# A change to a kernel

A Trainium2 kernel in Tile for eight cores. Each change is traced through the code before it is run; then its result is given, and at the end why.

## The inputs

From the reference program:

~~~python
D_MODEL = 1024
BATCH = 1
SEQ = 512
DEPTH = 2
GRID_W = 64
CTX_LEN = 256
N_MIXERS = 2
N_RWKV = (DEPTH + 1) // 2
N_GLA = DEPTH // 2
NORM_EPS = 1e-6
RWKV_HEAD = 64
RWKV_HEADS = D_MODEL // RWKV_HEAD
DECAY_LORA = 64
ICLR_LORA = 64
GATE_LORA = 128
RWKV_GN_EPS = 64e-5
GLA_HEADS = 4
GLA_QK = D_MODEL // 2
GLA_DK = GLA_QK // GLA_HEADS
GLA_DV = D_MODEL // GLA_HEADS
GLA_GATE_RANK = 16
GLA_GATE_NORM = 16.0
GLA_CHUNK = 64
GLA_CONV_CH = 2 * GLA_QK + D_MODEL
GLA_IN = GLA_CONV_CH + D_MODEL + 2 * GLA_GATE_RANK
CONV_K = 3
PEER_HEADS = 8
N_KEYS = 128
N_EXPERTS = N_KEYS * N_KEYS
PEER_QDIM = 256
PEER_TOPK = 16
PEER_BLOCK = 128
kernel_name = "hybrid_rwkv7_gla_peer_dit"
~~~

The reference program's inputs, by name, type and shape, before any split over the cores:

~~~text
x: bfloat16 [1, 512, 1024]
c: bfloat16 [1, 1024]
ctx: bfloat16 [1, 256, 1024]
c_ctx: bfloat16 [1024]
ada_w: bfloat16 [2, 1024, 6144]
ada_b: bfloat16 [2, 6144]
norm_mix: bfloat16 [2, 1024]
norm_ffn: bfloat16 [2, 1024]
rw_mix: bfloat16 [1, 6, 1024]
rw_w_rkv: bfloat16 [1, 3, 1024, 1024]
rw_w0: bfloat16 [1, 2, 1024]
rw_w1: bfloat16 [1, 2, 1024, 64]
rw_w2: bfloat16 [1, 2, 64, 1024]
rw_a0: bfloat16 [1, 2, 1024]
rw_a1: bfloat16 [1, 2, 1024, 64]
rw_a2: bfloat16 [1, 2, 64, 1024]
rw_g1: bfloat16 [1, 1024, 128]
rw_g2: bfloat16 [1, 128, 1024]
rw_k_k: bfloat16 [1, 1024]
rw_k_a: bfloat16 [1, 1024]
rw_r_k: bfloat16 [1, 16, 64]
rw_ln_w: bfloat16 [1, 1024]
rw_ln_b: bfloat16 [1, 1024]
rw_w_o: bfloat16 [1, 1024, 1024]
gla_w_in: bfloat16 [1, 1024, 3104]
gla_conv: bfloat16 [1, 3, 3, 1, 2048]
gla_gk_up: bfloat16 [1, 2, 16, 512]
gla_gk_b: bfloat16 [1, 2, 512]
gla_head_norm: bfloat16 [1, 256]
gla_w_o: bfloat16 [1, 1024, 1024]
peer_wq: bfloat16 [2, 1024, 2048]
peer_keys: bfloat16 [2, 8, 2, 128, 128]
peer_u: bfloat16 [2, 16384, 1024]
peer_v: bfloat16 [2, 16384, 1024]
final_norm: bfloat16 [1024]
~~~

## The kernel

This version passes the check below. Parts that the changes do not touch are left out, as marked.

~~~python
import concourse.bass as bass
import concourse.tile as tile
from concourse import mybir
F = mybir.dt
ACT = mybir.ActivationFunctionType
ALU = mybir.AluOpType
AX = mybir.AxisListType
GRP = [list(range(8))]
ALL8 = ("core_a", "core_b", "hbm")
KB = 1024
def input_shard_spec():
    return {
# ... lines 13 to 32 left out
class K:
    def __init__(self, tc, ins, outs, big, per, psp):
        self.tc, self.nc, self.ins, self.outs = tc, tc.nc, ins, outs
        self.big, self.per, self.psp = big, per, psp
        self.n = 0
        self.cc = 0
    def b(self, name, shape, dt, off):
        self.n += 1
        return self.big.tile(shape, dt, name=f"{name}_{self.n}", offset=int(off * KB))
    def p(self, name, shape, dt):
        self.n += 1
        return self.per.tile(shape, dt, name=f"{name}_{self.n}")
    def hold(self, off, kb, dep, eng):
        t = self.b("hold", [128, int(kb * 256)], F.float32, off)
        (eng.copy if eng is self.nc.scalar else eng.tensor_copy)(t[0:1, 0:1], dep)
    def ps(self, shape, dt=F.float32):
        self.n += 1
        return self.psp.tile(shape, dt, name=f"ps_{self.n}", tag="ps")
    def dump(self, name, ap, shape, dt):
        if DBG:
            d = self.nc.dram_tensor(name, shape, dt)
            self.nc.sync.dma_start(d.ap() if hasattr(d, "ap") and callable(d.ap) else d[tuple(slice(None) for _ in shape)], ap)
    def gather(self, dst, src, pat):
        tc = self.tc
        with tc.collective(replica_groups=GRP, shared_outs=[dst], sems=1) as cc:
            inc = cc.remote_dma_broadcast_einops(dst, src, remote_sem=cc.sems[0], repeat=pat)
            cc.wait_inc(cc.sems[0], inc, acquire=[dst])
    def a2a(self, dst, src, pat):
        tc = self.tc
        with tc.collective(replica_groups=GRP, shared_outs=[dst], sems=1) as cc:
            inc = cc.remote_dma_broadcast_einops(dst, src, remote_sem=cc.sems[0], rearrange=pat)
            cc.wait_inc(cc.sems[0], inc, acquire=[dst])
    def rsqrt(self, y, x, t, iters=2):
# ... lines 66 to 68 left out
        for _ in range(iters):
# ... lines 70 to 72 left out
    def rstd_cols(self, x, n, off, sc):
        nc = self.nc
        ps = self.ps([128, n])
        for w in range(2):
            sq = self.b("sq", [128, 4, n], F.bfloat16, off + w * n / 128)
# ... lines 78 to 86 left out
    def consts(self):
# ... lines 88 to 90 left out
        g.affine_select(idf[:], idf[:], [[-1, 128]], ALU.not_equal, 1.0, base=0, channel_multiplier=1)
        self.idh = self.p("idh", [128, 128], F.float16)
        v.tensor_copy(self.idh[:], idf[:])
        self.idb = self.p("idb", [128, 128], F.bfloat16)
# ... lines 95 to 97 left out
        self.ones_b = self.p("ones_b", [128, 128], F.bfloat16)
        v.memset(self.ones_b[:], 1.0)
        self.fi = self.p("fi", [128, 128], F.int32)
        g.iota(self.fi[:], [[1, 128]], base=0, channel_multiplier=0)
# ... lines 102 to 113 left out
    def vectors(self):
        nc, I = self.nc, self.ins
        e = nc.sync
        rows = lambda ap: ap.rearrange("(k p) -> k p", p=128)
        self.Wa = self.b("vrows_a", [32, 128], F.bfloat16, 172)
        e.dma_start(self.Wa[0:8, :], rows(I["c"][0]))
        e.dma_start(self.Wa[8:16, :], rows(I["c_ctx"][:]))
# ... lines 121 to 131 stand in the diff
        for r, nm in ((0, "rw_k_k"), (1, "rw_k_a"), (3, "rw_ln_w"), (4, "rw_ln_b")):
            e.dma_start(M[r:r + 1, :], I[nm][:, :])
        e.dma_start(M[2:3, :], I["rw_r_k"][:, :, :].rearrange("a h k -> a (h k)"))
        e.dma_start(M[5:7, :], I["rw_w0"][0])
        e.dma_start(M[7:9, :], I["rw_a0"][0])
    def turn_rows(self, dst, src, n):
        pt = self.ps([128, 128], F.bfloat16)
        self.nc.tensor.transpose(pt[:, 0:n], src[:], self.idb[0:n, 0:n])
        self.nc.vector.tensor_copy(dst, pt[:, 0:n])
    def vectors2(self):
        nc = self.nc
        self.vt = self.p("vt", [128, 104], F.float32)
        self.mt = self.p("mt", [128, 21], F.float32)
        self.turn_rows(self.vt[:, 0:32], self.Wa, 32)
        th = self.p("th", [128, 16], F.float32)
        nc.scalar.activation(th[:], self.vt[:, 0:16], ACT.Tanh, scale=0.5)
        nc.vector.tensor_scalar(th[:], th[:], 0.5, 0.5, ALU.mult, ALU.add)
        self.sc = self.p("sc", [128, 8, 2], F.float16)
        nc.vector.tensor_tensor(self.sc[:].rearrange("p k s -> p s k"), th[:].rearrange("p (s k) -> p s k", s=2),
                                self.vt[:, 0:16].rearrange("p (s k) -> p s k", s=2), ALU.mult)
        self.turn_rows(self.mt[:, 9:21], self.Ma, 12)
# ... lines 153 to 159 stand in the diff
        aw = self.b("adaw", [128, 8, 768], F.bfloat16, off)
        for h in range(4):
            self.nc.sync.dma_start(aw[:, 2 * h:2 * h + 2], self.ins["ada_w"][l, 256 * h:256 * h + 256].rearrange("(k p) e -> p k e", p=128))
        return aw
    def ada_mul(self, l, aw):
        nc = self.nc
        ps = self.ps([128, 12])
# ... lines 167 to 169 left out
        mine = self.mine if l == 0 else self.p("modm", [128, 6, 2], F.float32)
        mine = mine[:, 0:12].rearrange("p (j s) -> p j s", s=2) if l == 0 else mine[:]
        nc.vector.tensor_tensor(mine, ps[:].rearrange("p (j s) -> p j s", s=2),
                                self.mt[:, 9 + 6 * l:15 + 6 * l].unsqueeze(2).to_broadcast([128, 6, 2]), ALU.add)
        mod = self.p("mod", [128, 8, 12], F.float32)
        if l == 0:
            both = self.b("modlora", [128, 8, 204], F.float32, 57)
            self.gather(both[:], self.mine[:], "R p f -> S p R f")
            self.lora1 = both[:, :, 12:204].bitcast(F.bfloat16)
            nc.vector.tensor_copy(mod[:], both[:, :, 0:12])
        else:
            self.gather(mod[:], mine.rearrange("p j s -> p (j s)"), "R p f -> S p R f")
        self.mod[l] = mod[:].rearrange("p r (j s) -> p (r j) s", s=2)
    def modAB(self, l, kind, gcol):
# ... lines 184 to 186 left out
        nc.vector.scalar_tensor_tensor(A[:], m[:, 8 * kind + 8:8 * kind + 16, :], 1.0,
                                       self.vt[:, gcol:gcol + 8].unsqueeze(2).to_broadcast([128, 8, 2]), ALU.add, ALU.mult)
        return A, m[:, 8 * kind:8 * kind + 8, :]
    def load_x(self):
        nc, I = self.nc, self.ins
        pid = nc.sync.partition_id()
        xr = self.xr = self.b("xrows", [100, 1024], F.bfloat16, 168)
        x, c = I["x"][0], I["ctx"][0]
# ... lines 195 to 202 left out
    def stage_in(self):
        nc, v = self.nc, self.nc.vector
        ps = self.ps([128, 8, 128], F.bfloat16)
# ... lines 206 to 209 left out
    def stage_in2(self):
# ... lines 211 to 213 left out
        nc.scalar.copy(xT[:, :, 0:64], xP[:, :, 1:65])
        nc.scalar.copy(xT[:, :, 64:96], xP[:, :, 67:99])
        xn = self.b("xn", [128, 8, 100], F.float32, 42)
        v.tensor_tensor(xn[:], xP[:], rs[:].unsqueeze(1).to_broadcast([128, 8, 100]), ALU.mult)
        self.xn = xn
    def w_rkv(self, j, wts, hs=(0, 1)):
        ws = wts.setdefault(j, [])
        for h in hs:
            w = self.b(f"wrkv{j}{h}", [128, 4, 1024], F.bfloat16, 64 + 16 * j + 8 * h)
            self.nc.sync.dma_start(w[:], self.ins["rw_w_rkv"][0, j, 512 * h:512 * h + 512].rearrange("(k p) e -> p k e", p=128))
            ws.append(w)
    def project0(self, wts):
# ... lines 226 to 229 left out
        for s, (lo, hi) in enumerate(((0, 66), (66, 100))):
            n = hi - lo
            e = nc.gpsimd if s else v
            e.tensor_tensor(hP[:, :, lo:hi], xn[:, :, lo:hi], A[:, :, s:s + 1].to_broadcast([128, 8, n]), ALU.mult)
            e.tensor_tensor(hP[:, :, lo:hi], hP[:, :, lo:hi], B[:, :, s:s + 1].to_broadcast([128, 8, n]), ALU.add)
# ... lines 235 to 239 left out
        for (o, n, c0) in ((0, 64, 1), (64, 32, 67)):
            nc.scalar.copy(hc[:, :, o:o + n], hP[:, :, c0:c0 + n])
# ... lines 242 to 244 left out
        for j in (1, 4, 5, 2, 0, 3):
            t = self.b(f"xj{j}", [128, 8, 96], F.float16, 151 + 1.5 * j if j else 36)
            e = nc.gpsimd if j == 3 else v
            e.tensor_tensor(t[:], xh[:], self.mur[:, 8 * j:8 * j + 8, :], ALU.mult)
            e.tensor_tensor(t[:], t[:], hc[:], ALU.add)
            xj[j] = t
        hid = self.b("hid", [128, 3, 96], F.float16, 112)
        lw = self.lora1
        ps = self.ps([128, 3, 96])
        for q, j in enumerate((1, 4, 5)):
            for k in range(8):
                nc.tensor.matmul(ps[:, q, :], lhsT=lw[:, k, q * 128:q * 128 + 128], rhs=xj[j][:, k, :], start=k == 0, stop=k == 7)
        nc.scalar.activation(hid[:, 0, :], ps[:, 0, :], ACT.Tanh)
        nc.scalar.copy(hid[:, 1, :], ps[:, 1, :])
# ... lines 259 to 267 stand in the diff
        def proj(q, j):
            for half in range(2):
                ps = self.ps([128, 4, 96])
                for s in range(4):
                    S = 4 * half + s
                    for k in range(8):
                        nc.tensor.matmul(ps[:, s, :], lhsT=wts[q][k // 4][:, k % 4, S * 128:S * 128 + 128], rhs=xj[j][:, k, :], start=k == 0, stop=k == 7)
# ... lines 275 to 285 stand in the diff
        g.iota(pi[:], [[0, 128]], base=0, channel_multiplier=1)
        self.mk, self.mg = [], []
        xo = self.xo = self.b("xo", [128, 128], F.int32, 182.5)
        v.tensor_tensor(xo[:], pi[:], self.fi[:], ALU.bitwise_xor)
        for d in range(2):
# ... lines 291 to 295 left out
            self.mk.append(m)
        for d in range(2):
            m = self.p(f"mg{d}", [128, 128], F.uint16)
            v.scalar_tensor_tensor(m[:], xo[:], 64.0, self.mk[d][:, 1, :], ALU.is_lt, ALU.mult)
# ... lines 300 to 309 stand in the diff
            lv = self.b(f"lvl{d}", [128, 7, 128], F.float16, 16 + 1.75 * d)
            m = self.b(f"lvm{d}", [128, 128], F.float16, 183 + 0.25 * d)
            v.tensor_copy(m[:], self.mk[1 - d][:, 0, :])
            bc = lambda t: t[:].unsqueeze(1).to_broadcast([128, 7, 128])
            v.tensor_tensor(lv[:], df[:], bc(m), ALU.mult)
            v.tensor_tensor(lv[:], lv[:], bc(self.idh), ALU.add)
            self.lvl.append(lv)
    def rwkv_consts(self):
        nc, v, g = self.nc, self.nc.vector, self.nc.gpsimd
        self.rst = self.b("rst", [128, 768], F.float32, 21.5)
        g.memset(self.rst[:], 1.0)
        g.memset(self.rst[:].rearrange("p (a b) -> p a b", a=6)[:, :, 0:1], 0.0)
# ... lines 322 to 328 stand in the diff
        self.bdr = self.p("hselr", [128, 2], F.float32r)
        v.tensor_copy(self.bdr[:], self.bd[:])
        bt = self.p("bdx", [128, 6, 12], F.float32)
        g.memset(bt[:], 0.0)
        for i in range(6):
            g.tensor_copy(bt[:, i, 2 * i:2 * i + 2], self.bd[:])
        self.E = self.b("E", [12, 6, 128], F.float32r, 24.5)
        for q in range(2):
            ps = self.ps([128, 4, 128])
# ... lines 338 to 350 stand in the diff
        o = dst.rearrange("p (q e t) -> p e q t", e=2, t=128)
        t = t[:].rearrange("p (q e) t -> p e q t", e=2)
        sg = 1 if d == 0 else -1
        for e, op in enumerate((ALU.is_gt, ALU.is_ge)):
            self.nc.gpsimd.affine_select(o[:, e], t[:, e], [[0, 2], [sg, 128]], op, 0.0, base=0, channel_multiplier=-sg)
        self.nc.gpsimd.affine_select(o[:, 0, 1], o[:, 0, 1], [[-1, 128]], ALU.not_equal, 1.0, base=0, channel_multiplier=1)
    def rwkv_zero2(self):
        self.ABD = self.b("ABD", [128, 12, 128], F.float16, 157)
# ... lines 359 to 380 stand in the diff
            aa = self.b(f"aa{d}", [128, 768], F.float32, B_[1])
            for dst, q, wt, col in ((th, 0, self.w2, d), (aa, 1, self.a2, 2 + d)):
                for part, n0 in ((0, 0), (1, 256)):
                    n = 256 if part == 0 else 512
# ... lines 385 to 390 stand in the diff
            if d == 0:
                v.tensor_tensor_scan(c[:], self.rst[:], lw[:], 0.0, ALU.mult, ALU.add)
            else:
                v.tensor_tensor_scan(c[:, ::-1], self.rst[:], lw[:, ::-1], 0.0, ALU.mult, ALU.add)
            c3 = r3(c)
            ref = self.p("ref", [128, 6], F.float32)
            v.tensor_scalar(ref[:], c3[:, :, 127 if d == 0 else 0], 0.5, None, ALU.mult)
            v.tensor_tensor(c3, c3, ref[:].unsqueeze(2).to_broadcast([128, 6, 128]), ALU.subtract)
            E3 = self.b(f"E3{d}", [128, 768], F.float32, B_[4])
# ... lines 400 to 404 left out
            E1 = self.b(f"E1{d}", [128, 768], F.float32, B_[5])
            E2 = self.b(f"E2{d}", [128, 768], F.float32, B_[6])
# ... lines 407 to 410 left out
            g.tensor_tensor(dg[:], bc(self.idf[:], 6), es[:].unsqueeze(2).to_broadcast([128, 6, 128]), ALU.mult)
            a = self.b(f"a{d}", [128, 768], F.float32, B_[0])
            g.tensor_scalar(a[:], aa[:], 0.5, 0.5, ALU.mult, ALU.add)
            kd = self.b(f"kd{d}", [128, 768], F.float32, B_[3])
            v.tensor_scalar(kd[:], aa[:], kah[:], ka1[:], ALU.mult, ALU.add)
            g.tensor_tensor(a[:], a[:], E2[:], ALU.mult)
            KD.append(kd)
            for L, t in ((AA, a), (C, c), (E1s, E1), (E2s, E2), (E3s, E3), (ES, es), (EC, ec), (DG, dg)):
                L.append(t)
    def rwkv(self):
        nc, v, g, s = self.nc, self.nc.vector, self.nc.gpsimd, self.nc.scalar
        KKc, KAc, RKc = (self.mt[:, q:q + 1] for q in range(3))
        rkv = self.rkv[:].rearrange("p r (q t) -> p r q t", q=3)
        hid = self.hida[:].rearrange("p r (q t) -> p r q t", q=3)
        r3 = lambda t: t[:].rearrange("p (a b) -> p a b", a=6)
        bc = lambda ap, n: ap.unsqueeze(1).to_broadcast([128, n, 128])
# ... lines 427 to 430 left out
        base, (AA, C, E1s, E2s, E3s, ES, EC, DG, KD) = self.base, self.dec
        R, Kt, V = (self.b(nm, [128, 768], F.float16, 166 + 1.5 * q) for q, nm in enumerate("rkv"))
        for dst, src in zip(both(V), seq(rkv, 2)):
            s.copy(dst, src)
        QK, KI, BI = [], [], []
        for d in range(2):
            QK.append(self.b(f"QK{d}", [128, 6, 2, 128], F.float32r, (64, 101)[d]))
            KI.append(self.b(f"KI{d}", [128, 6, 128], F.float32r, (70, 107)[d]))
            BI.append(self.b(f"BI{d}", [128, 6, 128], F.float32r, (73, 76)[d]))
# ... lines 440 to 443 left out
        with self.tc.manual_schedule(engines={mybir.EngineType.DVE}):
            for dst, src in zip(both(Kt), seq(rkv, 1)):
                v.tensor_copy(dst, src)
            v.tensor_scalar(kraw[:], Kt[:], KKc, None, ALU.mult)
            s.activation(ksq[:], kraw[:], ACT.Square)
            ps = self.ps([128, 12])
            for i in range(6):
                nc.tensor.matmul(ps[:, 2 * i:2 * i + 2], lhsT=ksq[:, i * 128:i * 128 + 128], rhs=self.bdr[:], start=True, stop=True)
# ... lines 452 to 465 stand in the diff
                    nc.tensor.matmul(ps[:, i, :], lhsT=self.E[:, 3 * q + i, :], rhs=rn[:], start=True, stop=True)
                v.tensor_tensor(kk[:, 384 * q:384 * q + 384], ps[:].rearrange("p a b -> p (a b)"), kraw[:, 384 * q:384 * q + 384], ALU.mult)
# ... lines 468 to 475 stand in the diff
        pv = self.ps([128, 6, 128], F.float16)
        for i in range(6):
            nc.tensor.transpose(pv[:, i, :], V[:, i * 128:i * 128 + 128], self.idh[:])
# ... lines 479 to 499 stand in the diff
                    nc.tensor.matmul(ps[:, 256:512], lhsT=BI[d][hs, i, :], rhs=rhs, start=True, stop=True)
                    if i % 3 == 1:
# ... lines 502 to 545 stand in the diff
            if z < 4:
                ps = self.ps([128, 6, 64])
                for i in range(6):
                    nc.tensor.matmul(ps[:, i, :], lhsT=MKLB[:, 6 * z + i, 0:128], rhs=Vt[:, i, 64 * (z % 2):64 * (z % 2) + 64], start=True, stop=True)
                s.copy(KV[:, 6 * z:6 * z + 6, 64:128], ps[:])
            elif z == 4:
                pb = self.ps([128, 12])
                for i in range(6):
                    nc.tensor.matmul(pb[:, 2 * i:2 * i + 2], lhsT=rks[:, i * 128:i * 128 + 128], rhs=rk[:], start=True, stop=True)
                v.tensor_copy(bon[:], pb[:])
            elif z < 7:
# ... lines 557 to 560 left out
                s.copy(gt[:, 3 * q:3 * q + 3, :], ps[:])
            elif z == 7:
                g.tensor_tensor(wg[:], gt[:], bc(lnr[:, 0, :], 6), ALU.mult)
                g.tensor_tensor(bg[:].rearrange("p i (h c) -> p (i h) c", h=2), Vt[:].rearrange("p i (h c) -> p (i h) c", h=2),
                                bon[:].unsqueeze(2).to_broadcast([128, 12, 64]), ALU.mult)
                g.tensor_tensor(bg[:], bg[:], bc(lnr[:, 1, :], 6), ALU.add)
# ... lines 567 to 572 left out
        def stage_a(j, b):
            px = self.ps([128, 4, 128])
            for i in range(4):
                nc.tensor.matmul(px[:, i, :], lhsT=MKLB[:, 4 * b + i, 256:384], rhs=T[:, 4 * b + i, :], start=True, stop=True)
            v.tensor_tensor(X[:, 4 * b:4 * b + 4, :], px[:], bc(self.lvl[b // 3][:, j, :], 4), ALU.mult)
        def stage_b(j, b):
            if j < 6:
                p1 = self.ps([128, 4, 128])
                for i in range(4):
                    nc.tensor.matmul(p1[:, i, :], lhsT=TT[:, 4 * b + i, :], rhs=X[:, 4 * b + i, :], start=True, stop=True)
            p2 = self.ps([128, 4, 128])
            for i in range(4):
                nc.tensor.matmul(p2[:, i, :], lhsT=X[:, 4 * b + i, :], rhs=TT[:, 4 * b + i, :], start=True, stop=True)
            if j < 6:
                (v.tensor_copy if b % 3 == 0 else s.copy)(T[:, 4 * b:4 * b + 4, :], p1[:])
            s.copy(TT[:, 4 * b:4 * b + 4, :], p2[:])
# ... lines 589 to 596 left out
        for b in range(6):
            ps = self.ps([128, 4, 128])
            for i in range(4):
                nc.tensor.matmul(ps[:, i, :], lhsT=TT[:, 4 * b + i, :], rhs=KV[:, 4 * b + i, :], start=True, stop=True)
# ... lines 601 to 606 left out
        for d in range(2):
            ps = self.ps([128, 6, 64])
            for i in range(6):
                for h in range(2):
                    n = d * 12 + h * 6 + i
                    nc.tensor.matmul(ps[64 * h:64 * h + 64, i, :], lhsT=NUW[:, n, 0:64], rhs=tm[d][1][:, i, 64 * h:64 * h + 64], start=True, stop=True)
# ... lines 613 to 615 left out
            for i in range(6):
                for h in range(2):
                    n = d * 12 + h * 6 + i
                    o = ps[64 * h:64 * h + 64, i, :]
                    nc.tensor.matmul(o, lhsT=tm[d][0][:, i, 64 * h:64 * h + 64], rhs=Vt[:, i, 64 * h:64 * h + 64], start=True, stop=False)
                    nc.tensor.matmul(o, lhsT=tm[d][1][:, i, 64 * h:64 * h + 64], rhs=NUW[:, n, 64:128], start=False, stop=True)
            s.copy(BC[:, 6 * d:6 * d + 6, :], ps[:])
# ... lines 623 to 625 left out
        def q_t(d, q):
            ps = self.ps([128, 3, 128])
            for i in range(3):
                nc.tensor.matmul(ps[:, i, :], lhsT=self.idh[:], rhs=Rd[d][:, 3 * q + i, :], start=True, stop=False, skip_group_check=True)
                for h in range(2):
                    n = d * 12 + h * 6 + 3 * q + i
                    nc.tensor.matmul(ps[64 * h:64 * h + 64, i, :], lhsT=NUW[:, n, 0:64], rhs=MKLB[:, n, 384:512], start=False, stop=True, skip_group_check=True)
            s.copy(QT[:, 6 * d + 3 * q:6 * d + 3 * q + 3, :], ps[:])
        for step in range(5):
            for d in range(2):
# ... lines 636 to 638 left out
                else:
                    ps = self.ps([128, 64])
                    nc.tensor.matmul(ps[:], lhsT=self.ABD[:, a_, :], rhs=S16[:, a_, :], start=True, stop=True)
                    v.scalar_tensor_tensor(S[:, b_, :], S[:, a_, :], EC[d][:, a_ - 6 * d:a_ - 6 * d + 1], BC[:, a_, :], ALU.mult, ALU.add)
                    v.tensor_tensor(S[:, b_, :], S[:, b_, :], ps[:], ALU.add)
                v.tensor_copy(S16[:, b_, :], S[:, b_, :])
                for h in range(2):
                    s.copy(self.SBD[64 * h:64 * h + 64, b_, 64 * h:64 * h + 64], S[64 * h:64 * h + 64, b_, :])
# ... lines 647 to 649 left out
        for q in range(2):
            ps = self.ps([128, 3, 128])
            for i3 in range(3):
                i = 3 * q + i3
                mm = []
                for d in range(2):
                    if order[d][0] != i:
                        mm.append((ps[:, i3, :], QT[:, 6 * d + i, :], self.SBD[:, 6 * d + i, :]))
                    for h in range(2):
                        n = d * 12 + h * 6 + i
                        o = ps[:, i3, 64 * h:64 * h + 64]
                        mm.append((o, MKLB[:, n, 128:256], Vt[:, i, 64 * h:64 * h + 64]))
                        mm.append((o, MKLB[:, n, 384:512], NUW[:, n, 64:128]))
                mm.sort(key=lambda m: -m[0].shape[-1])
                for z, (o, a_, b_) in enumerate(mm):
                    nc.tensor.matmul(o, lhsT=a_, rhs=b_, start=z == 0, stop=z == len(mm) - 1, skip_group_check=True)
            s.copy(Y[:, 3 * q:3 * q + 3, :], ps[:])
        Y12 = Y[:].rearrange("p i (h c) -> p (i h) c", h=2)
        st = self.b("st", [128, 4, 12], F.float32, 95)
        v.tensor_reduce(st[:, 0, :], Y12, AX.X, ALU.add)
        v.tensor_scalar(st[:, 0, :], st[:, 0, :], 1.0 / 64, None, ALU.mult)
        v.tensor_tensor(Y12, Y12, st[:, 0, :].unsqueeze(2).to_broadcast([128, 12, 64]), ALU.subtract)
# ... lines 672 to 675 left out
        v.tensor_reduce(st[:, 1, :], ysq[:].rearrange("p i (h c) -> p (i h) c", h=2), AX.X, ALU.add)
        v.tensor_scalar(st[:, 1, :], st[:, 1, :], 1.0 / 64, 64e-5, ALU.mult, ALU.add)
        self.rsqrt(st[:, 2, :], st[:, 1, :], st[:, 3, :])
        v.tensor_tensor(Y12, Y12, st[:, 2, :].unsqueeze(2).to_broadcast([128, 12, 64]), ALU.mult)
# ... lines 680 to 682 left out
        for i in range(6):
            nc.tensor.transpose(pz[:, i, :], z16[:, i, :], self.idh[:])
        zs = self.b("zs", [128, 8, 96], F.float16, 90.5)
        s.copy(zs[:, :, 64:96], pz[:, 0:2, :].rearrange("p i (o t) -> p (i o) t", t=32))
        v.tensor_copy(zs[:, :, 0:64], pz[:, 2:6, :].rearrange("p i (o t) -> p (i o) t", t=64))
        zr = self.b("zr", [128, 8, 96], F.float16, 110)
        self.a2a(zr[:], zs[:], "R p S f -> S p R f")
# ... lines 690 to 700 left out
    def resid(self, ps, m, q, c0, n):
        nc, v = self.nc, self.nc.vector
        t = self.b("rsd", [128, 4, n], F.float32, 182.5)
        for s_, (lo, hi) in enumerate(((0, 64), (64, 96))):
            lo, hi = max(lo - c0, 0), min(hi - c0, n)
            if lo < hi:
                v.tensor_tensor(t[:, :, lo:hi], ps[:, :, lo:hi], m[:, 4 * q:4 * q + 4, s_:s_ + 1].to_broadcast([128, 4, hi - lo]), ALU.mult)
        x = self.xT[:, 4 * q:4 * q + 4, c0:c0 + n]
        v.tensor_tensor(x, x, t[:], ALU.add)
    def peer_consts(self):
        nc, v, g = self.nc, self.nc.vector, self.nc.gpsimd
        self.code = self.p("code", [128, 54], F.int32)
        self.rects = ((0, 1, 16, 0), (1, 1, 8, 16), (2, 2, 5, 24), (4, 4, 3, 34), (8, 8, 1, 46))
        for a0, na, nb, off in self.rects:
            g.iota(self.code[:, off:off + na * nb].rearrange("p (a b) -> p a b", a=na), [[16, na], [1, nb]], base=16 * a0, channel_multiplier=0)
        sel = self.sel = self.p("sel", [48, 3, 240], F.float16)
        v.memset(sel[:], 0.0)
# ... lines 718 to 724 stand in the diff
    def wq_load(self, l, off, dep):
        nc, v, I = self.nc, self.nc.vector, self.ins
        self.hold(off, 4, dep, nc.gpsimd)
        w = self.b("wqh", [128, 8, 256], F.bfloat16, off)
        nc.sync.dma_start(w[:], I["peer_wq"][l].rearrange("(k p) e -> p k e", p=128))
        kn = self.p("keysn", [128, 2, 128], F.bfloat16)
        nc.sync.dma_start(kn[:], I["peer_keys"][l, 0].rearrange("e n c -> n e c"))
        kT = self.p("kT", [128, 2, 128], F.bfloat16)
        self.wq[l], self.kT[l] = w, kT
        def finish():
            ps = self.ps([128, 2, 128], F.bfloat16)
# ... lines 736 to 739 left out
    def u_load(self, l):
        self.uT = self.b("uT", [128, 16, 8, 128], F.bfloat16, 32)
        for q in range(4):
            self.nc.sync.dma_start(self.uT[:, 4 * q:4 * q + 4], self.ins["peer_u"][l, 512 * q:512 * q + 512, :].rearrange("(i p) (k e) -> p i k e", p=128, e=128))
        self.uj = [lambda eng=0, i=i: self.u_turn(i, eng) for i in range(16)]
    def u_turn(self, i, eng):
        nc, u = self.nc, self.uT
        ps = self.ps([128, 8, 128], F.bfloat16)
        for k in range(8):
            nc.tensor.transpose(ps[:, k, :], u[:, i, k, :], self.idb[:])
        (nc.scalar.copy if eng == 0 else nc.vector.tensor_copy)(u[:, i], ps[:])
    def turn(self, m, eng=0):
        for i in range(m):
            if self.uj:
                self.uj.pop(0)(i % 2 if eng is None else eng)
    def v_load(self, l, eng):
        self.vw = self.b("vw", [128, 16, 1024], F.bfloat16, 64)
        for q in range(4):
            eng.dma_start(self.vw[:, 4 * q:4 * q + 4, :], self.ins["peer_v"][l, 512 * q:512 * q + 512, :].rearrange("(i p) d -> p i d", p=128))
    def norm_h(self, l, kind, gcol, n, off):
# ... lines 760 to 764 left out
        parts = [(s_, lo, hi) for s_, (lo, hi) in enumerate(((0, 64), (64, 96))) if lo < n]
        for s_, lo, hi in parts:
            v.tensor_tensor(xn[:, :, lo:hi], self.xT[:, :, lo:hi], A[:, :, s_:s_ + 1].to_broadcast([128, 8, hi - lo]), ALU.mult)
        v.tensor_tensor(xn[:], xn[:], rs[:].unsqueeze(1).to_broadcast([128, 8, n]), ALU.mult)
        for s_, lo, hi in parts:
            v.tensor_tensor(h[:, :, lo:hi], xn[:, :, lo:hi], B[:, :, s_:s_ + 1].to_broadcast([128, 8, hi - lo]), ALU.add)
        return h
    def peer(self, l, n, tail, during_out=()):
# ... lines 773 to 775 left out
        self.gather(hA[:].rearrange("p r k t -> p r (k t)"), h[:].rearrange("p k t -> p (k t)"), "R p f -> S p R f")
# ... lines 777 to 781 left out
        for q in range(ng):
            for e in range(2):
# ... lines 784 to 786 left out
                (s.copy if e else v.tensor_copy)(qT[:, e, w * q:w * q + w], ps[:].rearrange("p a b -> p (a b)"))
# ... lines 788 to 795 left out
        def fill(m):
            for _ in range(m):
                if jobs:
                    jobs.pop(0)()
        sp = self.b("spk", [128, nb * 2, 128], F.int32, 120)
        v16 = self.b("v16", [128, nb, 2, 16], F.float32, 127)
        for b2 in range(nb // 2):
# ... lines 803 to 806 left out
            v.scalar_tensor_tensor(sp[:, 4 * b2:4 * b2 + 4, :], ps[:].bitcast(F.int32), -128, self.fi[:].unsqueeze(1).to_broadcast([128, 4, 128]),
                                   ALU.bitwise_and, ALU.bitwise_or)
            for i in range(4 * b2, 4 * b2 + 4):
                src = sp[:, i, :].bitcast(F.float32)
                wk = self.b("mrw", [128, 128], F.float32, 128 + 0.5 * (i % 2))
                dst = v16[:, i // 2, i % 2, :]
                v.max(dst[:, 0:8], src)
                v.match_replace(wk[:], dst[:, 0:8], src, -3.0e38)
                v.max(dst[:, 8:16], wk[:])
        if l == 0:
            self.hold(64, 32, qT[0:1, 0, 0:1], g)
# ... lines 818 to 820 left out
        for a0, na, nbb, off in self.rects:
# ... lines 822 to 867 left out
        pt = self.ps([48, nb, 128], F.float16)
# ... lines 869 to 939 left out
    def gla_load(self):
        nc, v, I = self.nc, self.nc.vector, self.ins
# ... lines 942 to 947 left out
        C = I["gla_conv"][0].rearrange("a b o c -> (a b o) c")
# ... lines 949 to 963 left out
        pt = self.ps([128, 32], F.bfloat16)
# ... lines 965 to 979 left out
    def gla(self):
# ... lines 981 to 1064 left out
        for d in range(2):
# ... lines 1066 to 1085 left out
            pt = self.ps([128, 6, 128], F.float16)
# ... lines 1087 to 1093 left out
        pt = self.ps([128, 6, 128], F.float16)
# ... lines 1095 to 1108 left out
        for z in range(12):
            for d in range(2):
                ch, S, kt = order[d][z], Sst[d], KT[d]
                if z >= 4:
                    s.copy(S16[:, d, ch - 4, :], S[:, z % 2, :])
# ... lines 1114 to 1123 left out
        for d in range(2):
# ... lines 1125 to 1127 left out
            v.copy_predicated(AT[:, d, :, :], self.mg[d][:].unsqueeze(1).to_broadcast([128, 4, 128]), ps[:])
        src = self.b("osg", [128, 8, 2, 64], F.float16, 140)
# ... lines 1130 to 1132 left out
        v.tensor_scalar(src[:, :, 1, :], tg[:].rearrange("p (a b) -> p a b", a=8), self.hn2, None, ALU.mult)
        po = self.ps([128, 4, 128])
        for i in range(4):
            mm = []
            for d in range(2):
                mm.append((po[:, i, :], Vt[:, 2 + i, :], AT[:, d, i, :]))
            for d in range(2):
                for e in range(2):
                    ch = 2 * i + e
                    mm.append((po[:, i, 64 * e:64 * e + 64], S16[:, d, ch, :], qdec[d][:, 64 * ch:64 * ch + 64]))
            for z, (o, a_, b_) in enumerate(mm):
                nc.tensor.matmul(o, lhsT=a_, rhs=b_, start=z == 0, stop=z == len(mm) - 1, skip_group_check=True)
        s.copy(src[:, :, 0, :], po[:].rearrange("p i (e t) -> p (i e) t", e=2))
        rcv = self.b("org", [128, 8, 2, 64], F.float16, 146)
        self.a2a(rcv[:].rearrange("p r e t -> p r (e t)"), src[:].rearrange("p o e t -> p o (e t)"), "R p S f -> S p R f")
        on = self.b("on", [128, 8, 64], F.float32, 156)
# ... lines 1149 to 1151 left out
        ps = self.ps([128, 4, 64])
# ... lines 1153 to 1157 left out
        y, t = (self.b(nm, [128, 4, 64], F.float32, 153 + i) for i, nm in enumerate(("ysg", "ttg")))
# ... lines 1159 to 1161 left out
        v.tensor_tensor(zr[:].rearrange("p (a e) t -> p a e t", e=2), on[:].rearrange("p (a e) t -> p a e t", e=2),
                        y[:].unsqueeze(2).to_broadcast([128, 4, 2, 64]), ALU.mult)
        self.out_proj(zr, self.wo1, 64, 1)
    def final(self, hf, oc):
# ... lines 1166 to 1170 left out
        v.tensor_tensor(xn[:], x, self.vt[:, 48:56].unsqueeze(2).to_broadcast([128, 8, 32]), ALU.mult)
        rs = self.rstd_cols(x, 32, o + 1, o + 2)
        xb = self.b("xbf", [128, 8, 32], F.bfloat16, o + 4)
        v.tensor_tensor(xb[:], xn[:], rs[:].unsqueeze(1).to_broadcast([128, 8, 32]), ALU.mult)
        ps = self.ps([128, 2, 128], F.bfloat16)
# ... lines 1176 to 1178 left out
        mine = self.b("fmine", [128, 256], F.bfloat16, o + 5)
        s.copy(mine[:], ps[:].rearrange("p a b -> p (a b)"))
        allo = self.b("fall", [128, 8, 256], F.bfloat16, o + 6)
        self.gather(allo[:], mine[:], "R p f -> S p R f")
# ... lines 1183 to 1186 left out
def kernel(tc, ins, outs):
    nc = tc.nc
    with tc.sbuf_pool(name="per", bufs=1) as per, tc.sbuf_pool(name="big", bufs=1) as big, tc.psum_pool(name="psp", bufs=8) as psp:
        k = K(tc, ins, outs, big, per, psp)
# ... lines 1191 to 1195 left out
        k.load_x()
        k.vectors()
        aw0 = k.ada_load(0, 0)
        k.mine = k.p("mod_lora", [128, 204], F.float32)
        lm = k.mine[:, 12:204].bitcast(F.bfloat16)
# ... lines 1201 to 1218 stand in the diff
        nc.sync.dma_start(k.w2[:], ins["rw_w2"][0].rearrange("d r e -> (d r) e"))
        nc.sync.dma_start(k.a2[:], ins["rw_a2"][0].rearrange("d r e -> (d r) e"))
        nc.sync.dma_start(k.g2[:], ins["rw_g2"][0])
        lrow = k.p("lrow", [1, 256], F.bfloat16)
# ... lines 1223 to 1237 stand in the diff
        nc.vector.tensor_copy(k.hg[:, 2:6, :].rearrange("p i (o t) -> p i o t", t=64), hid[:, :, 2, 0:64].rearrange("p (i o) t -> p i o t", i=4))
        k.rwkv_zero2()
        onesb = k.p("onesb", [1, 128], F.bfloat16)
        nc.vector.memset(onesb[:], 1.0)
        ps = k.ps([128, 256])
        nc.tensor.matmul(ps[:], lhsT=onesb[:], rhs=lrow[:], start=True, stop=True)
        k.lnr = k.p("lnr", [128, 2, 128], F.float32)
        nc.scalar.copy(k.lnr[:].rearrange("p a b -> p (a b)"), ps[:])
        k.hold(32, 32, k.rkv[0:1, 0, 0:1], nc.gpsimd)
# ... lines 1247 to 1256 left out
~~~

## The check

Each version is built for the chip and then run in the instruction-level simulator with its race detector on. The run must end, and the outputs must be finite and agree with the reference within bounds. A version can fail by a data race, a semaphore race, a deadlock, NaN or inf, wrong values, a read of memory that it has not written, or a refusal by the build. The simulator fills memory that was never written with NaN and refuses most reads of bytes that still belong to an earlier tile. Tile gives a tile its slot at its first write; tiles of one tag take their slots in the order in which the code first writes them, while other ready work may be reordered; a deadlock over slots is found when the kernel is built.

## Change 1, to the kernel above

~~~diff
--- before.py
+++ after.py
@@ -121,11 +121,12 @@
         self.Ma = self.b("mrows_a", [12, 128], F.bfloat16, 173)
         e.dma_start(self.Ma[:], I["ada_b"][:, :].rearrange("l (j p) -> (l j) p", p=128))
         e.dma_start(self.Wa[16:32, :], I["norm_mix"][:, :].rearrange("l (k p) -> (l k) p", p=128))
+    def vectors_mix(self):
+        self.Wb = self.b("vrows_b", [72, 128], F.bfloat16, 172.5)
+        self.nc.sync.dma_start(self.Wb[24:72, :], self.ins["rw_mix"][0].rearrange("j (k p) -> (j k) p", p=128))
     def vectors_late(self):
         nc, I = self.nc, self.ins
         e = nc.sync
-        self.Wb = self.b("vrows_b", [72, 128], F.bfloat16, 172.5)
-        e.dma_start(self.Wb[24:72, :], I["rw_mix"][0].rearrange("j (k p) -> (j k) p", p=128))
         e.dma_start(self.Wb[0:16, :], I["norm_ffn"][:, :].rearrange("l (k p) -> (l k) p", p=128))
         e.dma_start(self.Wb[16:24, :], I["final_norm"][:].rearrange("(k p) -> k p", p=128))
         M = self.Mb = self.b("mrows_b", [9, 128], F.bfloat16, 173.5)
@@ -153,7 +154,7 @@
     def vectors3(self):
         self.turn_rows(self.vt[:, 32:104], self.Wb, 72)
         self.turn_rows(self.mt[:, 0:9], self.Mb, 9)
-        self.mur = self.b("mur", [128, 48, 96], F.float16, 127)
+        self.mur = self.b("mur", [128, 48, 96], F.float16, 166)
         for j in (1, 4, 5, 2, 0, 3):
             self.nc.scalar.copy(self.mur[:, 8 * j:8 * j + 8, :], self.vt[:, 56 + 8 * j:64 + 8 * j].unsqueeze(2).to_broadcast([128, 8, 96]))
     def ada_load(self, l, off):
@@ -259,9 +260,9 @@
         tg = self.b("tg", [128, 96], F.float32, 113)
         nc.scalar.activation(tg[:], ps[:, 2, :], ACT.Tanh, scale=0.5)
         v.tensor_scalar(hid[:, 2, :], tg[:], 0.5, 0.5, ALU.mult, ALU.add)
-        self.hold(72, 8, hid[0:1, 2, 0:1], v)
+        self.hold(64, 16, hid[0:1, 2, 0:1], v)
         self.hidr = hid[0:1, 2, 0:1]
-        self.w_rkv(0, wts, (1,))
+        self.w_rkv(0, wts)
         hida = self.hida = self.b("hida", [128, 8, 288], F.float16, 117.5)
         self.gather(hida[:], hid[:].rearrange("p q t -> p (q t)"), "R p f -> S p R f")
         src = self.b("rkvs", [128, 8, 3, 96], F.float16, 122.5)
@@ -275,11 +276,12 @@
                 nc.scalar.copy(src[:, 4 * half:4 * half + 4, q, :], ps[:])
         with self.tc.manual_schedule(engines={mybir.EngineType.PE}):
             proj(1, 2)
-            self.decays()
+            ta = self.decay_mul()
             proj(2, 3)
             proj(0, 0)
         rkv = self.rkv = self.b("rkvr", [128, 8, 288], F.float16, 113)
         self.a2a(rkv[:], src[:].rearrange("p s q t -> p s (q t)"), "R p S f -> S p R f")
+        self.decays(ta)
     def masks(self):
         nc, v, g = self.nc, self.nc.vector, self.nc.gpsimd
         pi = self.pi = self.b("pi", [128, 128], F.int32, 182)
@@ -300,10 +302,10 @@
             self.mg.append(m)
     def levels(self):
         nc, v, g = self.nc, self.nc.vector, self.nc.gpsimd
-        th = self.b("lvth", [128, 8, 128], F.float16, 12)
+        th = self.b("lvth", [128, 8, 128], F.float16, 38)
         for j in range(8):
             v.tensor_scalar(th[:, j, :], self.xo[:], float(1 << j), None, ALU.is_ge)
-        df = self.b("lvdf", [128, 7, 128], F.float16, 14)
+        df = self.b("lvdf", [128, 7, 128], F.float16, 40)
         v.tensor_tensor(df[:], th[:, 1:8, :], th[:, 0:7, :], ALU.subtract)
         self.lvl = []
         for d in range(2):
@@ -322,7 +324,6 @@
     def rwkv_consts2(self):
         nc, v, g = self.nc, self.nc.vector, self.nc.gpsimd
         self.bd = self.p("hsel", [128, 2], F.float32)
-        g.tensor_copy(self.bd[0:1, 0:1], self.hidr)
         g.memset(self.bd[:], 0.0)
         g.memset(self.bd[0:64, 0:1], 1.0)
         g.memset(self.bd[64:128, 1:2], 1.0)
@@ -338,13 +339,14 @@
             for i in range(3):
                 nc.tensor.transpose(ps[0:12, i, :], bt[:, 3 * q + i, :], self.idf[:])
             nc.scalar.copy(self.E[:, 3 * q:3 * q + 3, :], ps[0:12, 0:3, :])
-    def rwkv_zero(self):
+    def rwkv_zero(self, starts):
         g = self.nc.gpsimd
-        self.MKLB = self.b("MKLB", [128, 24, 512], F.float16, 127)
-        for z in range(8):
-            m = self.MKLB[:, 3 * z:3 * z + 3, :]
+        if 0 not in starts:
+            self.MKLB = self.b("MKLB", [128, 24, 512], F.float16, 127)
+        for n in starts:
+            m = self.MKLB[:, n:n + (1 if n in (0, 23) else 2), :]
             g.memset(m.rearrange("p a b -> p (a b)").bitcast(F.int32), 0)
-            g.tensor_copy(m[:, :, 256:384], self.idh[:].unsqueeze(1).to_broadcast([128, 3, 128]))
+            g.tensor_copy(m[:, :, 256:384], self.idh[:].unsqueeze(1).to_broadcast([128, m.shape[1], 128]))
     def mask_pool(self, d, dst, ps, off):
         t = self.b("pwt", [128, 4, 128], F.float32, off)
         self.nc.scalar.copy(t[:].rearrange("p a b -> p (a b)"), ps[:])
@@ -359,22 +361,19 @@
         self.SBD = self.b("SBD", [128, 12, 128], F.float16, 160)
         for t in (self.ABD, self.SBD):
             self.nc.gpsimd.memset(t[:].rearrange("p a b -> p (a b)").bitcast(F.int32), 0)
-    def decays(self):
-        nc, v, g, s, mt = self.nc, self.nc.vector, self.nc.gpsimd, self.nc.scalar, self.mt
+    def decay_mul(self):
+        nc, v, s, mt = self.nc, self.nc.vector, self.nc.scalar, self.mt
         KAc = mt[:, 1:2]
         hid = self.hida[:].rearrange("p r (q t) -> p r q t", q=3)
-        r3 = lambda t: t[:].rearrange("p (a b) -> p a b", a=6)
-        bc = lambda ap, n: ap.unsqueeze(1).to_broadcast([128, n, 128])
         seq = lambda x, q: (x[:, :, q, 64:96], x[:, :, q, 0:64])
         half = self.p("half", [128, 4], F.float32)
         v.tensor_scalar(half[:], mt[:, 5:9], 0.5, None, ALU.mult)
-        ka1 = self.p("ka1", [128, 1], F.float32)
+        ka1 = self.ka1 = self.p("ka1", [128, 1], F.float32)
         v.tensor_scalar(ka1[:], KAc, -0.5, 1.0, ALU.mult, ALU.add)
-        kah = self.p("kah", [128, 1], F.float32)
+        kah = self.kah = self.p("kah", [128, 1], F.float32)
         v.tensor_scalar(kah[:], KAc, 0.5, None, ALU.mult)
-        c1 = -0.5 * 0.6065306597126334
         base = self.base = ([80, 83, 86, 89, 92, 95, 98], [0, 3, 6, 9, 12, 175, 178])
-        AA, C, E1s, E2s, E3s, ES, EC, DG, KD = self.dec = [[] for _ in range(9)]
+        out = []
         for d in range(2):
             B_ = base[d]
             th = self.b(f"th{d}", [128, 768], F.float32, B_[0])
@@ -385,6 +384,18 @@
                     ps = self.ps([128, n])
                     nc.tensor.matmul(ps[:], lhsT=wt[64 * d:64 * d + 64, :], rhs=seq(hid, q)[part][64 * d:64 * d + 64], start=True, stop=True)
                     s.activation(dst[:, n0:n0 + n], ps[:], ACT.Tanh, bias=half[:, col:col + 1], scale=0.5)
+            out.append((th, aa))
+        return out
+    def decays(self, ta):
+        nc, v, g, s = self.nc, self.nc.vector, self.nc.gpsimd, self.nc.scalar
+        r3 = lambda t: t[:].rearrange("p (a b) -> p a b", a=6)
+        bc = lambda ap, n: ap.unsqueeze(1).to_broadcast([128, n, 128])
+        base, ka1, kah = self.base, self.ka1, self.kah
+        c1 = -0.5 * 0.6065306597126334
+        AA, C, E1s, E2s, E3s, ES, EC, DG, KD = self.dec = [[] for _ in range(9)]
+        for d in range(2):
+            B_ = base[d]
+            th, aa = ta[d]
             lw = self.b(f"lw{d}", [128, 768], F.float32, B_[2])
             v.tensor_scalar(lw[:], th[:], c1, c1, ALU.mult, ALU.add)
             c = self.b(f"c{d}", [128, 768], F.float32, B_[3])
@@ -452,14 +463,16 @@
             for dst, src in zip(both(R), seq(rkv, 0)):
                 v.tensor_copy(dst, src)
             v.tensor_tensor(KD[0][:], KD[0][:], Kt[:], ALU.mult)
+            v.tensor_tensor(KI[0][:], r3(KD[0]), r3(E2s[0]), ALU.mult)
+            v.tensor_tensor(QK[0][:, :, 1, :], r3(R), r3(E1s[0]), ALU.mult)
             v.tensor_scalar(ss[:, 0, :], ps[:], 1e-24, None, ALU.max)
             self.rsqrt(ss[:, 1, :], ss[:, 0, :], ss[:, 2, :])
             pt = self.ps([12, 128])
             nc.tensor.transpose(pt[:], ss[:, 1, :], self.idf[:])
             rn = self.b("rn", [12, 128], F.float32r, 173)
             s.copy(rn[:], pt[:])
-            v.tensor_tensor(KI[0][:], r3(KD[0]), r3(E2s[0]), ALU.mult)
-            v.tensor_tensor(QK[0][:, :, 1, :], r3(R), r3(E1s[0]), ALU.mult)
+            v.tensor_tensor(KD[1][:], KD[1][:], Kt[:], ALU.mult)
+            v.tensor_tensor(KI[1][:], r3(KD[1]), r3(E2s[1]), ALU.mult)
             for q in range(2):
                 ps = self.ps([128, 3, 128])
                 for i in range(3):
@@ -468,8 +481,6 @@
             v.tensor_tensor(QK[0][:, :, 0, :], r3(kk), r3(E3s[0]), ALU.mult)
             v.tensor_tensor(BI[0][:], r3(AA[0]), r3(kk), ALU.mult)
             g.tensor_tensor(BI[1][:], r3(AA[1]), r3(kk), ALU.mult)
-            v.tensor_tensor(KD[1][:], KD[1][:], Kt[:], ALU.mult)
-            v.tensor_tensor(KI[1][:], r3(KD[1]), r3(E2s[1]), ALU.mult)
             v.tensor_tensor(QK[1][:, :, 1, :], r3(R), r3(E1s[1]), ALU.mult)
             v.tensor_tensor(QK[1][:, :, 0, :], r3(kk), r3(E3s[1]), ALU.mult)
         Vt = self.b("Vt", [128, 6, 128], F.float16, 173.5)
@@ -479,21 +490,39 @@
         s.copy(Vt[:], pv[:])
         KV = self.b("KV", [128, 24, 128], F.float16, 112)
         MKLB = self.MKLB
-        Rd, tm = [], []
-        for d in range(2):
-            rd = self.b(f"Rd{d}", [128, 6, 128], F.float16, 118 + 1.5 * d)
-            g.tensor_tensor(rd[:], QK[d][:, :, 1, :].bitcast(F.float32), ES[d][:].unsqueeze(2).to_broadcast([128, 6, 128]), ALU.mult)
-            Rd.append(rd)
-        ksum = self.b("ksum", [128, 768], F.float32, 86)
+        ksum = self.b("ksum", [128, 768], F.float32, 0)
         g.tensor_tensor(ksum[:], KD[0][:], KD[1][:], ALU.add)
         rks = self.b("rks", [128, 768], F.float16, 181)
         g.tensor_tensor(rks[:], ksum[:], R[:], ALU.mult)
-        for d in range(2):
-            n0 = d * 12
+        T = self.b("T", [128, 24, 128], F.float16, 80)
+        TT = self.b("TT", [128, 24, 128], F.float16, 86)
+        X = self.b("X", [128, 24, 128], F.float16, 92)
+        tm = [[self.b(f"tm{d}{q}", [128, 6, 128], F.float16, 121 + 3 * d + 1.5 * (q - 1)) for q in (1, 2)] for d in range(2)]
+        def tm_part(d, q, w):
+            src = (QK, KI, BI)[q][d]
+            ps = self.ps([128, 3, 128])
+            for i in range(3):
+                lhs = src[:, 3 * w + i, 0, :] if q == 0 else src[:, 3 * w + i, :]
+                nc.tensor.matmul(ps[:, i, :], lhsT=lhs, rhs=DG[d][:, 3 * w + i, :], start=True, stop=True)
+            if q:
+                s.copy(tm[d][q - 1][:, 3 * w:3 * w + 3, :], ps[:])
+            else:
+                for h in range(2):
+                    a0 = 12 * d + 6 * h + 3 * w
+                    s.copy(KV[:, a0:a0 + 3, 0:64], ps[:, :, 64 * h:64 * h + 64])
+        def t_start(w):
+            d, sl = w // 2, slice(6 * w, 6 * w + 6)
+            v.tensor_tensor(TT[:, sl, :], MKLB[:, sl, 256:384], bc(self.lvl[1 - d][:, 0, :], 6), ALU.mult)
+            pt = self.ps([128, 6, 128], F.float16)
+            for i in range(6):
+                nc.tensor.transpose(pt[:, i, :], TT[:, 6 * w + i, :], self.idh[:])
+            s.copy(T[:, sl, :], pt[:])
+        for d in range(2):
+            parts = [(q, w) for q in (1, 2, 0) for w in range(2)]
             for h in range(2):
                 hs = slice(64 * h, 64 * h + 64)
-                for i in range(6):
-                    n = n0 + 6 * h + i
+                for z, i in enumerate((1, 0, 4, 2, 3, 5)):
+                    n = 12 * d + 6 * h + i
                     ps = self.ps([128, 512])
                     rhs = QK[d][hs, i, :, :].rearrange("p a b -> p (a b)")
                     nc.tensor.matmul(ps[:, 0:256], lhsT=KI[d][hs, i, :], rhs=rhs, start=True, stop=True)
@@ -502,44 +531,25 @@
                         self.mask_pool(d, MKLB[:, n, :], ps, 3 + 2 * (i // 3))
                     else:
                         v.copy_predicated(MKLB[:, n, :], self.mk[d][:].rearrange("p a b -> p (a b)"), ps[:])
-        for d in range(2):
-            n0 = d * 12
-            tmd = []
-            for q, src in ((1, KI[d]), (2, BI[d]), (0, QK[d])):
-                m = None if q == 0 else self.b(f"tm{d}{q}", [128, 6, 128], F.float16, 121 + 3 * d + 1.5 * (q - 1))
-                for w in range(2):
-                    ps = self.ps([128, 3, 128])
-                    for i in range(3):
-                        lhs = src[:, 3 * w + i, 0, :] if q == 0 else src[:, 3 * w + i, :]
-                        nc.tensor.matmul(ps[:, i, :], lhsT=lhs, rhs=DG[d][:, 3 * w + i, :], start=True, stop=True)
-                    if q == 0:
-                        for h in range(2):
-                            a0 = n0 + 6 * h + 3 * w
-                            s.copy(KV[:, a0:a0 + 3, 0:64], ps[:, :, 64 * h:64 * h + 64])
-                    else:
-                        s.copy(m[:, 3 * w:3 * w + 3, :], ps[:])
-                if q:
-                    tmd.append(m)
-            tm.append(tmd)
+                    if z % 2:
+                        tm_part(d, *parts.pop(0))
+                if d + h:
+                    t_start(2 * d + h - 1)
+        t_start(3)
+        Rd = []
+        for d in range(2):
+            rd = self.b(f"Rd{d}", [128, 6, 128], F.float16, 118 + 1.5 * d)
+            g.tensor_tensor(rd[:], QK[d][:, :, 1, :].bitcast(F.float32), ES[d][:].unsqueeze(2).to_broadcast([128, 6, 128]), ALU.mult)
+            Rd.append(rd)
         self.wo = self.b("wo", [128, 8, 1024], F.bfloat16, 0)
         nc.sync.dma_start(self.wo[:], self.ins["rw_w_o"][0].rearrange("(k p) e -> p k e", p=128))
-        T = self.b("T", [128, 24, 128], F.float16, 80)
-        TT = self.b("TT", [128, 24, 128], F.float16, 86)
-        X = self.b("X", [128, 24, 128], F.float16, 92)
-        for w in range(4):
-            d, sl = w // 2, slice(6 * w, 6 * w + 6)
-            v.tensor_tensor(TT[:, sl, :], MKLB[:, sl, 256:384], bc(self.lvl[1 - d][:, 0, :], 6), ALU.mult)
-            pt = self.ps([128, 6, 128], F.float16)
-            for i in range(6):
-                nc.tensor.transpose(pt[:, i, :], TT[:, 6 * w + i, :], self.idh[:])
-            s.copy(T[:, sl, :], pt[:])
         aw1 = self.ada_load(1, 64)
         fin = self.wq_load(0, 28, rks[0:1, 0:1])
         gt = self.b("gt", [128, 6, 128], F.float32, 76)
         wg = self.b("wg", [128, 6, 128], F.float32, 104)
         bg = self.b("bg", [128, 6, 128], F.float32, 107)
         rk = self.p("rkbd", [128, 2], F.float16)
-        bon = self.p("bon", [128, 12], F.float32)
+        bon = self.bon = self.p("bon", [128, 12], F.float32)
         lnr = self.lnr
         v.tensor_scalar(rk[:], self.bd[:], RKc, None, ALU.mult)
         def side(z):
@@ -718,7 +728,7 @@
         for e in range(3):
             g.affine_select(sel[:, e, 112:128], sel[:, e, 112:128], [[-1, 16]], ALU.not_equal, 1.0, base=-16 * e, channel_multiplier=1)
         self.ihr = self.p("ihr", [128, 128, 16], F.float16)
-        g.tensor_copy(self.ihr[0:1, 0, 0:1], self.MKLB[0:1, 0, 0:1])
+        g.tensor_copy(self.ihr[0:1, 0, 0:1], self.bon[0:1, 0:1])
         g.tensor_copy(self.ihr[:], self.ih[:].unsqueeze(2).to_broadcast([128, 128, 16]))
         self.ia = self.p("ia", [128, 16, 16], F.float16)
         v.tensor_copy(self.ia[:], self.ih[:, 0:16].unsqueeze(2).to_broadcast([128, 16, 16]))
@@ -1201,18 +1211,20 @@
         nc.sync.dma_start(lm[:, 0:128].rearrange("p (d e) -> p d e", d=2), ins["rw_w1"][0].rearrange("d p e -> p d e"))
         nc.sync.dma_start(lm[:, 128:256].rearrange("p (d e) -> p d e", d=2), ins["rw_a1"][0].rearrange("d p e -> p d e"))
         nc.sync.dma_start(lm[:, 256:384], ins["rw_g1"][0])
-        k.vectors_late()
+        k.vectors_mix()
         wts = {}
         k.w_rkv(1, wts, (0,))
+        k.vectors_late()
         k.vectors2()
         k.stage_in()
         k.ada_mul(0, aw0)
         k.stage_in2()
         k.flags()
         k.rwkv_consts()
+        k.rwkv_consts2()
+        k.vectors3()
         k.masks()
-        k.levels()
-        k.vectors3()
+        k.rwkv_zero((11, 14, 17, 20, 23))
         k.w2 = k.p("w2", [128, 128], F.bfloat16)
         k.a2 = k.p("a2", [128, 128], F.bfloat16)
         k.g2 = k.p("g2", [128, 128], F.bfloat16)
@@ -1223,15 +1235,14 @@
         nc.sync.dma_start(lrow[:, 0:128], ins["rw_ln_w"][:, :])
         nc.sync.dma_start(lrow[:, 128:256], ins["rw_ln_b"][:, :])
         k.hold(88, 24, k.mine[0:1, 0:1], nc.scalar)
-        k.hold(64, 8, k.mine[0:1, 0:1], nc.scalar)
         k.w_rkv(1, wts, (1,))
         k.w_rkv(2, wts)
-        k.w_rkv(0, wts, (0,))
         k.project0(wts)
-        k.hold(127, 24, k.hidr, nc.gpsimd)
         k.hold(157, 6, k.hidr, nc.gpsimd)
-        k.rwkv_zero()
-        k.rwkv_consts2()
+        nc.gpsimd.tensor_copy(k.MKLB[0:1, 0, 0:1], k.hidr)
+        k.rwkv_zero((0, 2, 5, 8))
+        k.hold(40, 2, k.hidr, nc.vector)
+        k.levels()
         hid = k.hida[:].rearrange("p r (q t) -> p r q t", q=3)
         k.hg = k.p("hg", [128, 6, 128], F.float16)
         nc.vector.tensor_copy(k.hg[:, 0:2, :].rearrange("p i (o t) -> p i o t", t=32), hid[:, :, 2, 64:96].rearrange("p (i o) t -> p i o t", i=2))
~~~

### Trace

1. Hunks in order.
- `vectors_mix` splits the `vrows_b` load.
- `mur` moves from 127 to 166 KB.
- `hold(64, 16, ...)` replaces two 8 KB holds, and both halves of `w_rkv(0)` follow it.
- `decays` splits into `decay_mul` (PE and ACT, with three small DVE instructions) and `decays(ta)`, which now follows the `a2a`.
- `levels` uses 38 and 40 KB and moves after `project0`.
- `rwkv_consts2` loses its `hidr` read and moves before `project0`.
- `rwkv_zero` takes a list of slices.
- In `rwkv`, the K and R products move earlier on DVE, `ksum` moves to 0 KB, the `tm` and `T`/`TT` starts interleave with the mask loop, and `Rd` moves later.
- `ihr` is gated by `bon` in place of `MKLB`.

2. `vectors_mix` creates `self.Wb` and fills rows 24:72. `vectors_late`, called later, fills 0:16 and 16:24. All 72 rows are written before `turn_rows(..., self.Wb, 72)`, so nothing unwritten is read.

3. `mur` is 48·96·2 = 9216 B, so 166–175 KB. It covers `xrows` (168–170), `vrows_a` (172), `vrows_b` (172.5), `mrows_a` (173) and `mrows_b` (173.5). Their printed readers are in `vectors2` and in the two `turn_rows` at the head of `vectors3`; `xrows` is taken up by `stage_in`, whose body is partly left out. All precede the first `mur` write in code order. Its last reader is the `xj` product. `R`, `Kt`, `V` (166–170.5), `rn` (173) and `Vt` (173.5) come in `rwkv`, and `E11` starts at 175. The offsets of `hP`, `hc` and `xh` are left out, so no claim is made on them.

4. Weights: j=0 occupies 64–80, j=1 80–96, j=2 96–112. The hold writes one element of 64–80 after `hid`, then both loads take 64–72 and 72–80. `wts[0]` gets half 0 then half 1, as `wts[q][k // 4]` expects. `QK0`, `KI0`, `BI0` and `BI1` reuse this space only after `proj(0, 0)`.

5. Does `decay_mul` overwrite live weights? `th0` and `aa0` take 80–86, over `wts[1]`, which `proj(1, 2)` has already read. `E20` at 98–101 lies over `wts[2]`, but is now written in `decays`, after `proj(2, 3)`. PE order is proj 1, decay products, proj 2, proj 0, as before. `ka1`, `kah` and `base` are carried on `self`, and `c1`, `r3`, `bc` are redefined. Every printed name in `decays` is bound; some of its lines are left out.

6. `levels`: `lvth` is 8·128·2 = 2 KB at 38–40, `lvdf` 1.75 KB at 40–41.75. The old home at 12 is now `E31` (12–15), which stays live, so the move is needed. `lvl` at 16–19.5 lies clear of 12–15 and of `rst` (21.5). The later `hold(32, 32, k.rkv...)` covers 32–64 and follows `levels` in code. Its presence in the passing code also suggests, without proving it, that no decay tile needed by `rwkv` lives in 32–64, and the printed `base` lists put none there. `xo` (182.5–183) has no printed overlapping tile before `levels` reads it.

7. Is every `MKLB` slice filled? First call: 11,12; 14,15; 17,18; 20,21; 23. Second: 0; 2,3; 5,6; 8,9. The missing ones are 1,4,7,10,13,16,19,22, all n%3 = 1. These have `i % 3 == 1`, where `mask_pool` writes e=0,1 over q=0,1, that is all 512 columns, and sets the identity diagonal at 256:384. All 24 slices are defined before `t_start` reads 256:384. The tile is created in the first call (`0 not in starts`), before the `MKLB[0:1, 0, 0:1]` write.

8. `MKLB` now owns 127–151 throughout `project0`. Printed tiles: `rkvs` 122.5–127, `hida` 117.5–122, `xj` 152.5–160, `xj0` 36–37.5. None enters 127–151, and `mur` has left. Likewise `E` (24.5–27.5) meets no printed `project0` tile.

9. `rwkv_consts2` no longer reads `hidr`, which would not yet exist. It needs `idf` and PSUM only, and `bd` is memset before its copies.

10. DVE block: `KI[0]` and `QK[0]` read `KD[0]`, `E2s[0]`, `R`, `E1s[0]`, all ready. `KI[1]` follows the `KD[1]` product. `KI1` (107–110) is now written before the last read of `kraw`; could they overlap? The offset of `kraw` is left out. `rwkv` unpacks `base`, which has nothing between 101 and 175. No printed line puts them together.

11. `ksum` at 0–3 replaces `a1` there. `BI[1]` reads `AA[1]` earlier in code on the same GpSimd queue. The Trainium skill warns that consecutive Pool instructions are no barrier between cores, but Tile tracks the overlapping tiles and inserts the wait. `pwt` at 3–5 and 5–7 does not touch 0–3.

12. `T` 80–86 and `TT` 86–92 begin earlier; `X` 92–98 is only created earlier, and its first write still stands in `stage_a`, after the loop. Occupants: `a0` (80, read by `BI[0]`), `kd0` (89, read by `KI[0]` and `ksum`), `E30` and `E10` (92, 95, read by `QK[0]`). All those readers precede the loop. Could `DG`, now read after `T` begins, lie there? Its offset is left out. `dg` is made before the last reads of `aa` and before `kd`, old `ksum` held 86 before the `DG` reads, and 80, 92, 95 are taken by live tiles. That makes it likely, but does not prove, that `DG` lies outside 80–98.

13. Loop: z=1,3,5 pop a part, three per h, six per d, emptying `parts`. `t_start` runs w=0 after (0,1), w=1 after (1,0), w=2 after (1,1), then w=3; each w reads slices 6w..6w+5, finished one pass earlier or, for w=3, just before. `tm[d][0]` is q=1 and `tm[d][1]` is q=2, at the old offsets 121, 122.5, 124, 125.5. `KV` rows are 12d+6h+3w, as before.

14. PSUM: each of these tiles fits 2 KiB (512 fp32, 384 fp32, or 768 f16 = 1536 B). A `pt` waits for `TT`, which waits for earlier mask tiles and for work that stands before the loop (`lvl`, the readers of `kd0`), so eight slots rotate without a cycle.

15. `Rd` now follows the loop; it still precedes `ada_load(1, 64)` over `QK0` and `wg` (104) over `QK1`. `wo` at 0–16 follows `pwt`, `ksum`, `kd1`, `E31`.

16. `bon` is in the persistent pool, written at z == 4. The call to `peer_consts` is left out, so its order relative to `rwkv` is not shown.

17. No fault is followed to the end. The riskiest new access is the early `TT` write over `kd0`, closed by `g.tensor_tensor(ksum[:], KD[0][:], KD[1][:], ALU.add)` standing before the loop. If something fails, a hidden tile offset under `mur`, `MKLB` or `E` giving a slot deadlock is likeliest. The forecast is a pass.

Verdict before the run: it passes the check (chance of passing: 75 in 100).

### Result

The version passed the check.

## Why change 1 passed

A near version deadlocked:

~~~text
concourse.bass_interp.DeadlockException: Deadlock detected!
Tile hold_127_757 (needed by I-758, InstTensorCopy from kernel.py::47) is waiting for a slot of tag 'offset=14336 bytes=2048 bufs=1 align_bytes=32' of pool 'big' (bufs=1); live tiles on the bytes of that tag's free slots: E31_118_728.
Tile lvth_128_759 (needed by I-760, InstTensorScalarPtr from kernel.py::307) is waiting for a slot of tag 'offset=12288 bytes=2048 bufs=1 align_bytes=32' of pool 'big' (bufs=1); live tiles on the bytes of that tag's free slots: E31_118_728.
[cut]
~~~

From that version to this one:

~~~diff
--- before.py
+++ after.py
@@ -303,8 +303,8 @@
     def levels(self):
         nc, v, g = self.nc, self.nc.vector, self.nc.gpsimd
-        th = self.b("lvth", [128, 8, 128], F.float16, 12)
+        th = self.b("lvth", [128, 8, 128], F.float16, 38)
         for j in range(8):
             v.tensor_scalar(th[:, j, :], self.xo[:], float(1 << j), None, ALU.is_ge)
-        df = self.b("lvdf", [128, 7, 128], F.float16, 14)
+        df = self.b("lvdf", [128, 7, 128], F.float16, 40)
         v.tensor_tensor(df[:], th[:, 1:8, :], th[:, 0:7, :], ALU.subtract)
         self.lvl = []
@@ -491,4 +491,8 @@
         KV = self.b("KV", [128, 24, 128], F.float16, 112)
         MKLB = self.MKLB
+        ksum = self.b("ksum", [128, 768], F.float32, 0)
+        g.tensor_tensor(ksum[:], KD[0][:], KD[1][:], ALU.add)
+        rks = self.b("rks", [128, 768], F.float16, 181)
+        g.tensor_tensor(rks[:], ksum[:], R[:], ALU.mult)
         T = self.b("T", [128, 24, 128], F.float16, 80)
         TT = self.b("TT", [128, 24, 128], F.float16, 86)
@@ -538,8 +542,4 @@
             g.tensor_tensor(rd[:], QK[d][:, :, 1, :].bitcast(F.float32), ES[d][:].unsqueeze(2).to_broadcast([128, 6, 128]), ALU.mult)
             Rd.append(rd)
-        ksum = self.b("ksum", [128, 768], F.float32, 9)
-        g.tensor_tensor(ksum[:], KD[0][:], KD[1][:], ALU.add)
-        rks = self.b("rks", [128, 768], F.float16, 181)
-        g.tensor_tensor(rks[:], ksum[:], R[:], ALU.mult)
         self.wo = self.b("wo", [128, 8, 1024], F.bfloat16, 0)
         nc.sync.dma_start(self.wo[:], self.ins["rw_w_o"][0].rearrange("(k p) e -> p k e", p=128))
@@ -1242,5 +1242,5 @@
         nc.gpsimd.tensor_copy(k.MKLB[0:1, 0, 0:1], k.hidr)
         k.rwkv_zero((0, 2, 5, 8))
-        k.hold(14, 2, k.hidr, nc.vector)
+        k.hold(40, 2, k.hidr, nc.vector)
         k.levels()
         hid = k.hida[:].rearrange("p r (q t) -> p r q t", q=3)
~~~

The easiest break was the scratch of `levels()`. It now runs after `project0`, so after `decays(ta)` has made `E31` at `B_[4]` = 12. `E31` is 768 fp32 values, 3 KB, so 12–15.

Its printed late reader is `v.tensor_tensor(QK[1][:, :, 0, :], r3(kk), r3(E3s[1]), ALU.mult)`, in `rwkv`, in the DVE `manual_schedule` block.

The near version put `lvth` at 12–14 and the hold at 14–16, both on DVE, ahead of that reader. The message says both slots wait and names `E31_118_728` as the live tile on each. The read that would free `E31` never comes; which link ties it to those waiting instructions, the cut message does not show.

`self.b("lvth", ..., 38)`, `self.b("lvdf", ..., 40)` and `k.hold(40, 2, k.hidr, nc.vector)` leave 12–15 alone, and the build ends.

The `ksum` hunks likely close a second wait, which the cut message does not show. At 9, `ksum` lies on `kd1` (9–12), which its own instruction reads. Standing after the loop, it also read `kd0` (89–92) later in the code than the first write of `TT` (86–92), which waits for that read. Placed at 0, it no longer lies on `kd1`; before the loop, its read of `kd0` stands ahead of the `TT` write that waits for it. That slot rule is from the code and the message.

On a chip. No chip run of this version is shown, and a pass in the simulator leaves that open.

The trace in hindsight. Step 6 decided it: `lvth` at 38–40, with `E31` at 12–15 still live, "so the move is needed". Steps 11 and 12 cover `ksum` and the bytes under `TT`, though step 11 does not note that `ksum` may not sit on `kd1`.

Step 3 (`hP`, `hc`, `xh`), step 10 (`kraw`), step 12 (`DG`) and step 16 (the call to `peer_consts`) rested on left-out offsets or order. Step 6 inferred the use of 32–64 from a later hold. The pass shows that none of these broke this version in the build or the simulator.

To carry over. When a routine with scratch at fixed offsets moves past code that fills a long-lived tile, compare its offsets with that tile's bytes, and find on which engine and in which order the tile's last reader stands. Also check that a new tile does not sit on another tile that its own first write reads.
